# A change to a kernel

A Trainium2 kernel in raw Bass. Each change is traced through the code before it is run; then its result is given, and at the end why.

## The inputs

From the reference program:

~~~python
D_MODEL = 1024
BATCH = 1
SEQ = 256
DEPTH = 1
CHUNK = 64
RET_HEADS = 4
RET_DK = 128
RET_DV = 256
RET_QK_WIDTH = RET_HEADS * RET_DK
RET_V_WIDTH = RET_HEADS * RET_DV
LRU_WIDTH = 1024
LRU_BLOCKS = 4
LRU_BLOCK = LRU_WIDTH // LRU_BLOCKS
LRU_CONV = 4
LRU_C = 8.0
LRU_MIN_RAD = 0.9
LRU_MAX_RAD = 0.999
D_FF = 3 * D_MODEL
FFN_CONV = 3
ROPE_BASE = 10000.0
RMS_EPS = 1e-6
GN_EPS = 1e-6
IN_SIZES = (RET_QK_WIDTH, RET_QK_WIDTH, RET_V_WIDTH, RET_V_WIDTH,
            LRU_WIDTH, LRU_WIDTH, D_MODEL, D_MODEL)
D_IN = sum(IN_SIZES)
SPLIT_POINTS = tuple(sum(IN_SIZES[:i + 1]) for i in range(len(IN_SIZES) - 1))
DEPTH_2 = 2
D_MIX = D_MODEL
GLA_HEADS = 4
GLA_DV = 64
GLA_DK = GLA_DV // 2
GLA_GATE_RANK = 16
GLA_TAU = 16.0
GLA_CHUNK = 64
CONV_CH = D_MIX // 4
CONV_WIDTH = 31
SWA_Q_HEADS = 8
SWA_KV_HEADS = 2
SWA_HEAD_DIM = 64
SWA_WINDOW = 128
SWA_BLOCK = 128
D_FF_2 = 2816
LN_EPS = 1e-5
_drawn_inputs = setup_inputs
def setup_inputs(seed=0):
    out = dict(first_inputs(seed))
    for name, value in second_inputs(seed + 1).items():
        if name != "x":
            out[name + "_2"] = value
    return out
def setup_inputs(seed=0):
    import zlib
    import numpy as np
    out = dict(_drawn_inputs(seed))
    spreads = {}
    factors = {'merge_gate_b': 8.0,
     'ret_gn_w': 4.042,
     'lru_b_r': 52.164,
     'lru_b_i': 29.375,
     'ffn_conv_b': 2.881,
     'conv_ln_b_2': 3.617,
     'lru_conv_b': 3.187,
     'norm2_w': 2.786}
    for name, (base, spread) in spreads.items():
        noise = np.random.default_rng([zlib.crc32(name.encode()), seed]).standard_normal(out[name].shape)
        drawn = base * np.exp(spread * noise) if base else spread * noise
        out[name] = __import__('jax').numpy.asarray(drawn.astype(out[name].dtype))
    for name, factor in factors.items():
        out[name] = (out[name] * factor).astype(out[name].dtype)
    return out
~~~

## The kernel

This version passes the check below. Parts that the changes do not touch are left out, as marked.

~~~python
from contextlib import ExitStack
import numpy as np
import concourse.bass as bass
from concourse import mybir
F32 = mybir.dt.float32
F32R = mybir.dt.float32r
I32 = mybir.dt.int32
U8 = mybir.dt.uint8
ACT = mybir.ActivationFunctionType
ALU = mybir.AluOpType
AX = mybir.AxisListType.X
P = 128
# ... lines 13 to 15 left out
KT = D // P
UC = 256
FT = UC // P
NS = 3
# ... lines 20 to 23 left out
SWH, SWD = 8, 64
GH, GDK, GDV = 4, 32, 64
TAPS = 31
RING = 4
LEV = 8
RMS_EPS = 1e-6
# ... lines 30 to 37 left out
U1_OUT = 38
U1_UP = 42
U1_DOWN = U1_UP + NF1
U1_END = U1_DOWN + 12
# ... lines 42 to 52 left out
G1_UP = 44
# ... lines 54 to 65 left out
HELD = 3
SHARED = (20, 10)
SUM_TAPS = [(f, tap) for f in range(2) for tap in range(SHARED[f])]
SUM_AT = [n - f - 1 for n, (f, tap) in enumerate(SUM_TAPS)]
# ... lines 70 to 76 stand in the diff
    both, last = units[:-HELD], units[-HELD:]
    return [(c, t) for c in both for t in range(TT)] + [(c, t) for t in range(TT) for c in last]
def head_passes(units):
    first, both = units[:HELD], units[HELD:]
# ... lines 81 to 95 left out
(N_LRU, N_IN, N_UP1, N_F, N_L) = (-2, -1, 0, 1, 2)
# ... lines 97 to 100 left out
EARLY = 2
# ... lines 102 to 106 left out
VCOL = 128
# ... lines 108 to 111 left out
def tables():
# ... lines 113 to 121 left out
    half = (a[:, None] // 64 * 64 + np.arange(64)[None, :])
# ... lines 123 to 125 left out
        after = (a[:, None] > mid[None, :]) & (a[:, None] <= a[None, :])
        before = (a[:, None] > a[None, :]) & (a[:, None] <= mid[None, :])
# ... lines 128 to 141 left out
    names, at, parts = {}, 0, []
# ... lines 143 to 147 left out
    return names, np.concatenate(parts, axis=1), near.transpose(1, 0, 2).reshape(P, -1).astype(np.float32)
COLS, TABLE, MASKS = tables()
NKEEP = COLS["alibi"][1]
NFIRST = COLS["lev"][0]
def after(eng, s, n, e=0):
# ... lines 153 to 156 left out
def build(nc, io, out):
    with ExitStack() as ctx:
        def sb(name, shape, dt=F32, scope=ctx):
            return scope.enter_context(nc.sbuf_tensor(name, shape, dt))
        def sem(name):
            return ctx.enter_context(nc.semaphore(name))
        x_t = sb("x_t", [P, TT, D])
        hn = sb("hn", [P, KT, T])
        sq = sb("sq", [P, KT, T])
# ... lines 166 to 174 left out
        def a_tiles(stage):
            return operand_pair(a_pair, A_AT[stage])
# ... lines 177 to 180 left out
        raw = [sb(f"raw{s}", [P, KT, UC]) for s in range(NS)]
        w_hi = [sb(f"w_hi{s}", [P, KT, UC], F32R) for s in range(NS)]
        w_lo = [sb(f"w_lo{s}", [P, KT, UC], F32R) for s in range(NS)]
# ... lines 184 to 186 left out
        ident, means, headsel = const("ident"), const("means"), const("headsel")
        masks = sb("masks", [P, LEV - 1, 64], U8)
        vecs = sb("vecs", [P, 4, VCOL])
        var2, rstd2 = sb("var2", [P, 2]), sb("rstd2", [P, 2])
        var8, rstd8 = sb("var8", [P, 8]), sb("rstd8", [P, 8])
        ms4, mp2 = sb("ms4", [P, 4]), sb("mp2", [P, 2])
        var4, rs4 = sb("var4", [P, 4]), sb("rs4", [P, 4])
# ... lines 194 to 196 left out
        one = sb("one", [P, 1])
# ... lines 198 to 250 left out
        lg, qs, ca = (pt[:, a:a + 2 * n, :].rearrange("p (n b) i -> p n (b i)", b=2)
                      for a, n in ((0, 5), (10, 4), (18, 2)))
        tap_ring, tap_sum = hn, (hn[:, 7, :], hn[:, 6, :])
        ks, v_t = sq2[:, 0, :], sq2[:, 1, :]
        stream = [ctx.enter_context(nc.psum_tensor(f"stream{n}", [P, 512], F32)) for n in range(3)]
# ... lines 256 to 263 stand in the diff
        x_loaded, early_loaded = [sem(f"x_loaded{h}") for h in range(2)], [sem(f"early_loaded{n}") for n in range(2 * EARLY)]
        early_w_hi, early_w_split, early_hi_ready, early_split = (sem(n) for n in (
# ... lines 266 to 273 stand in the diff
        gain_loaded, x_added, y_squared, x_squared, xt_full, pair_gated, ht_full = (sem(n) for n in (
            "gain_loaded", "x_added", "y_squared", "x_squared", "xt_full", "pair_gated", "ht_full"))
        var8_ready, rstd8_ready = sem("var8_ready"), sem("rstd8_ready")
        op_ready, op_hi_ready, op_split = sem("op_ready"), sem("op_hi_ready"), sem("op_split")
        hb_ready = sem("hb_ready")
        th_ready, h_hi_ready, h_split, tap_ready, conv_done, csq_ready, cube_ready = (sem(n) for n in (
            "th_ready", "h_hi_ready", "h_split", "tap_ready", "conv_done", "csq_ready", "cube_ready"))
        ang_ready, trig_ready, rot_done, act_gate, lam_arg, lam_exp, lru_conv0, lru_act = (sem(n) for n in (
            "ang_ready", "trig_ready", "rot_done", "act_gate", "lam_arg", "lam_exp", "lru_conv0", "lru_act"))
        o_pair, o_sq, ge_sq, ge_cube, ge_th, ge_done, v_ready, sqrt_done = (sem(n) for n in (
            "o_pair", "o_sq", "ge_sq", "ge_cube", "ge_th", "ge_done", "v_ready", "sqrt_done"))
        ez_ready, lev_ready, e_ready, qe_ready, ke_ready, zeroed, gate_ready = (sem(n) for n in (
            "ez_ready", "lev_ready", "e_ready", "qe_ready", "ke_ready", "zeroed", "gate_ready"))
        half_done, pv_full, pt_full, pt_free = (sem(n) for n in ("half_done", "pv_full", "pt_full", "pt_free"))
# ... lines 288 to 320 left out
        def _(sp):
# ... lines 322 to 341 left out
            def pair(first, second):
# ... lines 343 to 430 left out
        def _(pool):
# ... lines 432 to 437 left out
            def inverse_root(to, of, n):
                done["root"] += 1
                pool.wait_ge(var_ready, done["root"])
                nc.gpsimd.tensor_tensor(to, of, mhalf[:, 0:1].broadcast_to([P, n]), ALU.pow).then_inc(rstd_ready, 1)
            def half_lo(c):
                s = c % NS
                pool.wait_ge(w_hi_ready, c + 1 - EARLY)
                nc.gpsimd.tensor_tensor(w_lo[s][:, 4:KT, :], raw[s][:, 4:KT, :], w_hi[s][:, 4:KT, :].bitcast(F32),
                                        ALU.subtract).then_inc(w_half_split, 1)
            def tile_roots(post, pre, up=None):
                for at in [0, 1] * post + [2, 3] * pre:
                    inverse_root(rs4[:, at:at + 1], var4[:, at:at + 1], 1)
                    if up is not None and at == 0:
                        half_lo(up + 1)
# ... lines 452 to 460 left out
            def angles(n):
# ... lines 462 to 472 left out
                for cn, base in ((c1, ang_t[:, 1, :]), (c2, r), (c3, r)):
                    plink(nc.gpsimd.tensor_scalar(ang_t[:, 3, :], ang_t[:, 2, :], -cn, None, ALU.mult))
# ... lines 475 to 490 stand in the diff
                g_mix = G1_END + GL * l
# ... lines 492 to 518 left out
        def _(act):
# ... lines 520 to 532 left out
            def hi(c):
                if c >= TOTAL_UNITS:
                    return
                s = c % NS
                act.wait_ge(raw_loaded[s], loads(c))
                if c >= NS:
                    act.wait_ge(unit_used, USED[c - NS])
                n = 16 if c in GATE_UNITS else UC
                nc.scalar.activation(w_hi[s][:, :, 0:n], raw[s][:, :, 0:n], ACT.Copy).then_inc(w_hi_ready, 1)
# ... lines 542 to 574 left out
            def operand_hi(dst, src, ready, used=0):
                act.wait_ge(*ready)
                if used:
                    act.wait_ge(unit_used, USED[used - 1])
                nc.scalar.activation(dst, src, ACT.Copy).then_inc(op_hi_ready, 1)
# ... lines 580 to 595 stand in the diff
            for k in range(2, 6):
                early_hi(k)
            early_w(0, 1)
            for k in range(6, KT):
                early_hi(k)
# ... lines 601 to 607 stand in the diff
                act.wait_ge(x_loaded[h], 16)
            for t in range(TT):
                nc.scalar.activation(x_scrap[:, t, :], x_t[:, t, :], ACT.Square,
                                     accum_out=ms2[:, t:t + 1]).then_inc(x_stat, 1)
            for u in range(4):
                if u != 1:
                    hi(u + 2)
                act.wait_ge(unit_used, USED[u])
# ... lines 616 to 618 left out
                nc.scalar.activation(qk_raw[:, 2 * u:2 * u + 2, :], pair2(stream[u % 3][:, :]), ACT.Copy).then_inc(group_evac, 1)
# ... lines 620 to 622 left out
            act.dma_start(masks_f32, io["masks"]).then_inc(late_loaded, 16)
            act.dma_start(keep[:, NFIRST:NKEEP], io["table"][:, NFIRST:NKEEP]).then_inc(late_loaded, 16)
# ... lines 625 to 630 stand in the diff
            nc.scalar.activation(cos2[:, :], ang[:, 1, :], ACT.Sin).then_inc(trig_ready, 1)
# ... lines 632 to 638 left out
            for k in range(KT):
                nc.scalar.activation(xc[:, k, :], xl[:, k, 3:3 + T], ACT.Identity,
                                     bias=vecs[:, 0, V1["lconv_b"] + k:V1["lconv_b"] + k + 1],
                                     scale=vecs[:, 0, V1["lconv_w"] + 24 + k:V1["lconv_w"] + 25 + k]).then_inc(lru_conv0, 1)
# ... lines 643 to 656 left out
            for n in range(8):
# ... lines 658 to 664 left out
                dst = la if n < 4 else i_gate
# ... lines 666 to 673 left out
            for n in range(8):
# ... lines 675 to 679 left out
                dst = ga if n < 4 else gb
# ... lines 681 to 685 left out
                if n == 0:
# ... lines 687 to 690 left out
                    nc.scalar.activation(a_sq[:, :, :], a_lru[:, :, :], ACT.Square).then_inc(lru_act, 1)
# ... lines 692 to 701 left out
            hi(U1_OUT + 2)
            hi(U1_OUT + 3)
            x_half_square(1, 0, 0)
# ... lines 705 to 714 stand in the diff
                nc.scalar.activation(h_hi[:, j, :], hb[:, j % 3, :], ACT.Copy).then_inc(h_hi_ready, 1)
# ... lines 716 to 718 left out
            for j in range(NF1):
                act.wait_ge(unit_used, USED[U1_UP + j])
# ... lines 721 to 775 left out
            def between(i, last, scale, group=None, col=None, next_scale=None):
                y_square(last, 0, 1, scale)
                if group is None:
                    y_square(last, 1, 1, scale)
                elif col:
                    hi(last + 1)
                    turned_hi(i, 0, group, col)
                    hi(last + 2)
                    y_square(last, 1, 1, scale)
                    hi(last + 3)
                    turned_hi(i, 1, group, col)
                    x_square(i, 0, next_scale)
                    x_square(i, 1, next_scale)
                else:
                    hi(last + 1)
                    turned_hi(i, 0, group, col, 0)
                    hi(last + 2)
                    turned_hi(i, 0, group, col, 1)
                    hi(last + 3)
                    y_square(last, 1, 1, scale)
                    x_square(i, 0, next_scale)
                    turned_hi(i, 1, group, col)
                    x_square(i, 1, next_scale)
# ... lines 799 to 902 left out
        def _(dve):
# ... lines 904 to 912 left out
            def lo(c):
                if c >= TOTAL_UNITS:
                    return
                dve.wait_ge(w_hi_ready, c + 1 - EARLY)
                n = 16 if c in GATE_UNITS else UC
                part(c, slice(0, 4 if c in POOL_UNITS else KT), n).then_inc(w_split, 1)
# ... lines 919 to 929 stand in the diff
                V.tensor_tensor(dst, src, hi_part.bitcast(F32), ALU.subtract).then_inc(op_split, 1)
# ... lines 931 to 934 left out
            def normalise(group, col):
                def lo_tile(k):
                    dve.wait_ge(a_hi_ready, k + 1)
                    V.tensor_tensor(a_lo[:, k, :], hn[:, k, :], a_hi[:, k, :].bitcast(F32),
                                    ALU.subtract).then_inc(a_split, 1)
# ... lines 940 to 959 left out
            def two_halves(at, t, squared, eps):
                dve.wait_ge(y_squared, squared)
                V.scalar_tensor_tensor(out=var4[:, at + t:at + t + 1], in0=ms4[:, 2 * t:2 * t + 1], scalar=eps,
                                       in1=ms4[:, 2 * t + 1:2 * t + 2], op0=ALU.add, op1=ALU.add).then_inc(var_ready, 1)
# ... lines 964 to 966 left out
            def add_half(c, t, n):
                dve.wait_ge(unit_used, DONE[c, t])
                V.tensor_tensor(halve(x_t, t, n), halve(x_t, t, n), y_bank(t, n), ALU.add).then_inc(x_added, 1)
            def gained(t, n, squared):
                dve.wait_ge(y_squared, squared)
                return mark(V.tensor_tensor(halve(y_gain, t, n), y_bank(t, n), gain[:, 512 * n:512 * n + 512], ALU.mult))
# ... lines 973 to 978 left out
            def half_log1p(dst, s, s2, e):
# ... lines 980 to 986 left out
                link(V.scalar_tensor_tensor(out=dst, in0=dst, scalar=1.0, in1=s, op0=ALU.add, op1=ALU.mult))
            def early_lo(k):
                dve.wait_ge(early_hi_ready, k // 2 * 2 + 2)
                V.scalar_tensor_tensor(out=e_lo[:, k, :], in0=psm[:, k // 2, k % 2 * T:k % 2 * T + T],
                                       scalar=vecs[:, 0, V1["norm1"] + k:V1["norm1"] + k + 1],
                                       in1=e_hi[:, k, :].bitcast(F32), op0=ALU.mult, op1=ALU.subtract).then_inc(early_split, 1)
            def early_w(c, h):
                dve.wait_ge(early_w_hi, 2 * c + h + 1)
# ... lines 995 to 1003 stand in the diff
            for k in range(2, 6):
# ... lines 1005 to 1010 left out
            dve.wait_ge(x_stat, TT)
            V.tensor_scalar(var2[:, :], ms2[:, :], 1 / D, RMS_EPS, ALU.mult, ALU.add).then_inc(var_ready, 1)
            lo(2)
            lo(3)
            inv_rms(PS7_N0)
# ... lines 1016 to 1021 stand in the diff
            dve.wait_ge(group_evac, 4)
            def over_tiles(ap):
                return ap.rearrange("p (o n) -> p o n", o=1).broadcast_to([P, KT, T])
            for n in range(4):
# ... lines 1026 to 1028 left out
                elif n == 1:
                    rot1 = mark(V.tensor_tensor(qk_sw[:, :, :], qk_sw[:, :, :], over_tiles(sin2[:, :]), ALU.mult))
# ... lines 1031 to 1039 stand in the diff
                    m = slice(n - 1, n + 1)
                    for t in range(TT):
# ... lines 1042 to 1143 left out
            for n in range(8):
                lo(U1_GATES + n + 2)
                dve.wait_ge(act_gate, 20 + 2 * n + 2)
                dst = (ga if n < 4 else gb)[:, 2 * (n % 4):2 * (n % 4) + 2, :]
# ... lines 1148 to 1166 left out
            for n in range(4):
# ... lines 1168 to 1176 left out
                dst = ga[:, 2 * n:2 * n + 2, :]
                V.tensor_tensor(dst, dst, pair2(stream[g % 3][:, :]), ALU.mult).then_inc(group_evac, 1)
            for n in range(4):
# ... lines 1180 to 1182 left out
                dst, acc = gb[:, 2 * n:2 * n + 2, :], ga[:, 2 * n:2 * n + 2, :]
                V.tensor_tensor(dst, dst, pair2(stream[g % 3][:, :]), ALU.mult).then_inc(group_evac, 1)
                dve.wait_ge(group_evac, g + 1)
                V.tensor_tensor(acc, acc, dst, ALU.add).then_inc(op_ready, 1)
# ... lines 1187 to 1192 left out
            def scaled(t):
                dve.wait_ge(rstd_ready, root_count(N_UP1, False, t))
                for h in range(2):
                    V.tensor_scalar(halve(y_gain, t, h), halve(x_t, t, h), rs4[:, 2 + t:3 + t], None, ALU.mult).then_inc(x_ready, 1)
            add_half(U1_OUT + 2, 0, 0)
            add_half(U1_OUT + 3, 0, 1)
# ... lines 1199 to 1206 stand in the diff
            turned_lo(N_UP1, 1, 0, V1["norm2"])
            lo(U1_UP + 1)
            lo(U1_UP + 2)
            def hidden_lo(j):
                dve.wait_ge(h_hi_ready, j + 1)
                V.tensor_tensor(h_lo[:, j, :], hb[:, j % 3, :], h_hi[:, j, :].bitcast(F32), ALU.subtract).then_inc(h_split, 1)
# ... lines 1213 to 1259 left out
            lo(U1_END)
            turned_lo(N_F, 0, 2, 0, 0)
# ... lines 1262 to 1268 stand in the diff
            next_variance(N_F, 1, 4 * RMS_EPS)
            def ffn(c0, f, i):
# ... lines 1271 to 1277 left out
                def pair_lo(g):
                    dve.wait_ge(h_hi_ready, NF1 + NG * f + g + 1)
                    V.tensor_tensor(h_lo[:, 2 * g:2 * g + 2, :], pair2(h_bank(g)), h_hi[:, 2 * g:2 * g + 2, :].bitcast(F32),
                                    ALU.subtract).then_inc(h_split, 1)
# ... lines 1282 to 1303 left out
            def between(i, last, at, group=None, col=None, next_eps=None):
                squared = y_squares(i)
                two_halves(0, 0, squared + 3, 4 * RMS_EPS)
                at[0].append(gained(0, 1, squared + 3))
                residual(i, 0, at[0])
                def second():
                    two_halves(0, 1, squared + 4, 4 * RMS_EPS)
                    at[1].append(gained(1, 1, squared + 4))
                if group is None:
                    second()
                    residual(i, 1, at[1])
                elif col:
                    lo(last + 1)
                    turned_lo(i, 0, group, col)
# ... lines 1318 to 1333 stand in the diff
                    next_variance(i, 1, next_eps)
            b_hi, b_lo = b_tiles(B_MIX)
            for l in range(LAYERS):
                c0, g0 = U1_END + UL * l, G1_END + GL * l
# ... lines 1338 to 1382 left out
                def read_pair(n, dst, scale):
# ... lines 1384 to 1392 stand in the diff
                    for n in range(2):
# ... lines 1394 to 1436 left out
                read_pair(5, sq2[:, :, :], 1.0)
                conv(0, 2)
                gla_scores(1)
                read_pair(6, qs[:, 0:2, :], SWD ** -0.5)
# ... lines 1441 to 1448 stand in the diff
                softmax_shift(1)
# ... lines 1450 to 1455 left out
                V.tensor_scalar(var8[:, :], psm[:, 3, 0:8], RMS_EPS, None, ALU.add).then_inc(var8_ready, 1)
# ... lines 1457 to 1486 left out
                V.tensor_tensor(yc[:, :, :], yc[:, :, :], over2(cbank[:, T:2 * T]), ALU.subtract).then_inc(centred, 1)
                lo(cm + 11)
                dve.wait_ge(stat_full, st0 + ST_CVAR + 1)
                V.tensor_scalar(var2[:, :], cbank[:, 0:2], LN_EPS, None, ALU.add).then_inc(centred_var, 1)
# ... lines 1491 to 1494 left out
                link(ins)
# ... lines 1496 to 1503 stand in the diff
                operand_lo(b_lo[:, 2:4, :], hn[:, 2:4, :], b_hi[:, 2:4, :])
                part(cm + 12, slice(4, KT)).then_inc(w_split, 1)
                i, last, squared = N_L + 3 * l + 1, cm + 12, y_squares(N_L + 3 * l + 1)
                dve.wait_ge(gain_loaded, 16 * i)
                at = [[gained(0, 0, squared + 1)]]
                two_halves(0, 0, squared + 2, RMS_EPS)
                at[0].append(gained(0, 1, squared + 2))
                residual(i, 0, at[0])
                lo(last + 1)
# ... lines 1513 to 1523 stand in the diff
                next_variance(i, 1, 4 * RMS_EPS)
# ... lines 1525 to 1530 left out
        def _(pe):
# ... lines 1532 to 1535 left out
            def split_unit(c):
                pe.wait_ge(w_split, c + 1)
# ... lines 1538 to 1555 left out
            def token_major(s, dst, col, width, at, begin, a_hi, a_lo, tiles=range(TT), ready=None):
                for t in tiles:
                    to = dst[:, at + t * width:at + t * width + width]
                    tok = slice(t * P, t * P + P)
                    for k in range(KT):
                        w = slice(col, col + width)
                        if ready:
                            ready(k)
                        mm(to, a_hi[:, k, tok], w_hi[s][:, k, w], begin and t == 0 and k == 0, False)
# ... lines 1565 to 1571 stand in the diff
                for n, k in enumerate(ks):
                    if n == 2 and c in POOL_UNITS:
                        pe.wait_ge(w_half_split, POOL_UNITS.index(c) + 1)
                    if ready:
                        ready(k)
                    begin, end = first and n == 0, last and n == len(ks) - 1
# ... lines 1578 to 1588 stand in the diff
                    cols = slice(512 * n, 512 * n + 512)
# ... lines 1590 to 1595 stand in the diff
                        if n + j == 2:
                            end_pass(ins, c, t)
                        elif last and (n, j) == (0, 1):
                            ins.then_inc(half_done, 1)
                        if between[2 * n + j]:
                            between[2 * n + j]()
            def spin(bank, n):
                for _ in range(n):
                    mm(bank[:, 0:P], ident, ident, True, True)
            def turn(i, t, src):
                for bank, ks in xt_parts(t):
                    pe.wait_ge(x_ready, x_count(i, t, ks[0] // 4))
# ... lines 1608 to 1613 left out
            def a_ready(i, t):
                return lambda k: pe.wait_ge(a_split, KT + 2 * KT * i + KT * t + k + 1)
            def inverse_rms(rstd):
# ... lines 1617 to 1626 stand in the diff
                    for t in range(TT):
                        at = (k % 2) * T + t * P
                        ins = nc.tensor.transpose(psm[:, k // 2, at:at + P], x_t[:, t, k * P:k * P + P], ident)
                    if k % 2:
                        ins.then_inc(x_turned, 1)
                spin(stream[1], 4)
            def early_unit(c, middle=None):
                to, h, l = stream[c], w_hi[c], w_lo[c]
                for k in range(KT):
                    if k == 0:
                        pe.wait_ge(early_w_split, c + 1)
                    if k == KT // 2:
                        if middle:
                            middle()
                        split_unit(c)
                    pe.wait_ge(early_split, k + 1)
                    for f in range(2):
                        at, n = slice(f * T, f * T + T), slice(f * P, f * P + P)
# ... lines 1645 to 1651 left out
            def project(c, g, bank, hi_t, lo_t, ready=None, between=None):
                split_unit(c)
                bank_free(g)
                feature_major(c % NS, bank, BOTH[0:1], hi_t, lo_t, True, False, ready=ready)
                if between:
                    between()
                end_pass(feature_major(c % NS, bank, BOTH[1:2], hi_t, lo_t, False, True), c)
            for u in range(8):
                if u < EARLY:
                    early_unit(u, norm_roots if u else None)
                elif u < 4:
                    project(u, u, stream[u % 3], e_hi, e_lo)
# ... lines 1664 to 1671 stand in the diff
                if u == 4:
                    pe.wait_ge(ps7_free, PS7_SINK)
# ... lines 1674 to 1683 stand in the diff
                for t in range(TT):
                    for h in range(HEADS):
                        ins = mm(ps7[:, 4 * t + h:4 * t + h + 1], sq[:, 2 * h, t * P:t * P + P], means[:, 1:2],
# ... lines 1687 to 1735 left out
            for c, t in tail_passes(range(U1_OUT, U1_UP)):
                n, m = WIDE_ORDER[c - U1_OUT]
                if (c, t) == (U1_UP - 1, 1):
# ... lines 1739 to 1751 stand in the diff
                    first, last = (c - c0) % 6 == 0, (c - c0) % 6 == 5
                    if (c, t) == (c0 + 11, 1) and next_turn:
                        next_turn()
                    ks = range(4 * kg, min(4 * kg + 4, nf))
                    if (n, t) == (0, 0):
                        pe.wait_ge(h_split, split(ks[-1]))
# ... lines 1758 to 1770 left out
            def ffn(c0, f, i, next_turn):
                a_hi, a_lo = a_tiles(i - 1)
                def second_tile():
                    if i == N_L:
                        spin(psm[:, 0, :], 1)
                    turn(i - 1, 1, x_t)
                    if i == N_L:
                        spin(ps7, 1)
                for c, t in head_passes(range(c0, c0 + NF2)):
                    j = c - c0
                    g, m = j // 2, j % 2
# ... lines 1782 to 1788 stand in the diff
                down(c0 + NF2, NF2, lambda k: NF1 + NG * f + k // 2 + 1, f, next_turn)
            for l in range(LAYERS):
                c0, g0 = U1_END + UL * l, G1_END + GL * l
# ... lines 1792 to 1821 left out
                def window_scores(b):
# ... lines 1823 to 1825 left out
                    for n in range(4):
                        half, j = n % 2, 2 * b + n // 2
                        part = slice(SWD * half, SWD * half + SWD)
# ... lines 1829 to 1922 left out
                for t in range(TT):
                    for h in range(GH):
                        part, at, v = value(h)
                        mm(gla_out[part, at + t * P:at + t * P + P], vg[0:64, t, v], s_gla[0:64, t, h, :], h < 2 and t == 0, False)
                for h in range(GH):
                    part, at, v = value(h)
# ... lines 1929 to 1932 left out
                for t in range(TT):
                    for h in range(GH):
                        part, at, v = value(h)
# ... lines 1936 to 1947 left out
                def window_out():
                    for h in range(SWH):
                        f, part = h // 2, slice(SWD * (h % 2), SWD * (h % 2) + SWD)
                        half, j = h // 4, h % 4
# ... lines 1952 to 1965 left out
                for f in range(2):
                    for t in range(TT):
                        for h in range(2):
                            at, part = 4 * t + 2 * f + h, slice(GDV * h, GDV * h + GDV)
# ... lines 1970 to 1994 left out
                conv_steps = {(0, 0): conv_mean, (0, 3): conv_variance, (1, 3): conv_root}
                for step, (c, t) in enumerate(tail_passes(range(cm + 9, cm + 13))):
                    m = MIX_ROWS[c - cm - 9]
# ... lines 1998 to 2004 stand in the diff
    from concourse.bass_utils import run_bass_kernel_spmd as run
    def rows(name, *index):
        return np.asarray(inputs[name])[index].reshape(-1, P)
    vec_rows = np.zeros((P, 4, VCOL), np.float32)
# ... lines 2009 to 2022 left out
    sink = np.asarray(inputs["swa_sinks_2"]).reshape(LAYERS, 2, 2, 2).transpose(0, 2, 3, 1).reshape(LAYERS, 1, 8)
    diag = np.zeros((P, LAYERS, 32, P), np.float32)
    for tap, slot in zip(range(SHARED[1], TAPS), TAP_SLOT):
# ... lines 2026 to 2032 stand in the diff
    for name in ("x", "positions", "w_in", "w_ret_o", "lru_w_r", "lru_w_i", "w_lru_o", "w_out", "ffn_w_up", "ffn_w_down",
                 "ffn_w_gate_2", "ffn_w_up_2", "ffn_w_down_2", "w_in_2", "w_out_2", "norm_f_w", "norm_g_2"):
        sent[name] = np.ascontiguousarray(inputs[name])
    nc = bacc.Bacc("TRN2", target_bir_lowering=False, num_devices=1)
    io = {name: nc.dram_tensor(f"in_{name}", a.shape, mybir.dt.from_np(a.dtype), kind="ExternalInput").ap()
# ... lines 2038 to 2042 left out
~~~

## The check

Each version is built for the chip and then run in the instruction-level simulator with its race detector on. The run must end, and the outputs must be finite and agree with the reference within bounds. A version can fail by a data race, a semaphore race, a deadlock, NaN or inf, wrong values, a read of memory that it has not written, or a refusal by the build. The simulator fills memory that was never written with NaN and refuses most reads of bytes that still belong to an earlier tile.

## Change 1, to the kernel above

~~~diff
--- before.py
+++ after.py
@@ -70,7 +70,7 @@
 N_SUMS, RING_N = len(SUM_TAPS) - sum(n > 0 for n in SHARED), 6
 DVE_N, PE_N = TAPS - SHARED[0], TAPS - SHARED[1]
 FF_UNITS = [U1_END] + [U1_END + UL * l + n for l in range(LAYERS) for n in (UL_UP_B, UL)][:-1]
-POOL_UNITS = [c + 1 for c in FF_UNITS]
+POOL_UNITS = [U1_UP] + [c + 1 for c in FF_UNITS]
 GATE_UNITS = [U1_END + UL * l + UL_MIX + 1 for l in range(LAYERS)]
 TAP_SLOT = (0, 1, 2, 3, 16, 17, 18, 19, *range(4, 16), *range(20, 31))
 def tail_passes(units):
@@ -256,8 +256,8 @@
         psm = ctx.enter_context(nc.psum_tensor("psm", [P, 4, 512], F32))
         ps7 = ctx.enter_context(nc.psum_tensor("ps7", [P, 512], F32))
         raw_loaded = [sem(f"raw_loaded{s}") for s in range(NS)]
-        w_hi_ready, w_split, w_half_split, unit_used = (sem(n) for n in (
-            "w_hi_ready", "w_split", "w_half_split", "unit_used"))
+        w_hi_ready, w_split, w_half_split, last_half, unit_used = (sem(n) for n in (
+            "w_hi_ready", "w_split", "w_half_split", "last_half", "unit_used"))
         rg_done, group_evac = sem("rg_done"), sem("group_evac")
         psm_full, psm_free, ps7_full, ps7_free, stat_full = (sem(n) for n in (
             "psm_full", "psm_free", "ps7_full", "ps7_free", "stat_full"))
@@ -266,8 +266,7 @@
             "early_w_hi", "early_w_split", "early_hi_ready", "early_split"))
         ident_loaded, first_loaded, vecs_loaded, small_loaded, late_loaded = (sem(n) for n in (
             "ident_loaded", "first_loaded", "vecs_loaded", "small_loaded", "late_loaded"))
-        x_turned, x_stat, vecs_turned, vecs_ready, out_stored = (sem(n) for n in (
-            "x_turned", "x_stat", "vecs_turned", "vecs_ready", "out_stored"))
+        x_turned, x_stat, out_stored = (sem(n) for n in ("x_turned", "x_stat", "out_stored"))
         pool_init, dve_chain, act_chain, pool_chain = (sem(n) for n in ("pool_init", "dve_chain", "act_chain", "pool_chain"))
         x_ready, var_ready, rstd_ready, normed, a_hi_ready, a_split = (sem(n) for n in (
             "x_ready", "var_ready", "rstd_ready", "normed", "a_hi_ready", "a_split"))
@@ -475,16 +474,18 @@
                     plink(nc.gpsimd.tensor_tensor(r, base, ang_t[:, 3, :], ALU.add))
                 plink(nc.gpsimd.tensor_scalar(r, r, offset, 3.1415925, ALU.add, ALU.min))
                 nc.gpsimd.tensor_scalar(r, r, -3.1415925, None, ALU.max).then_inc(ang_ready, 1)
+            inverse_root(rstd2[:, :], var2[:, :], 2)
             pool.wait_ge(ident_loaded, 16)
             pool.wait_ge(small_loaded, 16 * N_SMALL)
             angles(0)
-            inverse_root(rstd2[:, :], var2[:, :], 2)
             angles(1)
             pool.wait_ge(o_sq, 1)
             halves = sq[:, :, :].rearrange("p (h d) n -> p h d n", d=2)
             nc.gpsimd.tensor_tensor(halves[:, :, 0, :], halves[:, :, 0, :], halves[:, :, 1, :], ALU.add).then_inc(o_pair, 1)
             power_heads(8)
-            tile_roots(False, True)
+            inverse_root(rs4[:, 2:3], var4[:, 2:3], 1)
+            half_lo(U1_UP)
+            inverse_root(rs4[:, 3:4], var4[:, 3:4], 1)
             tile_roots(True, True, U1_END)
             for l in range(LAYERS):
                 tile_roots(True, True)
@@ -580,16 +581,17 @@
             def op(n):
                 return op_ready, n
             def early_hi(k):
-                act.wait_ge(vecs_ready, 1)
+                act.wait_ge(first_loaded, 16)
                 act.wait_ge(x_turned, k // 2 + 1)
                 nc.scalar.activation(e_hi[:, k, :], psm[:, k // 2, k % 2 * T:k % 2 * T + T], ACT.Identity,
                                      scale=vecs[:, 0, V1["norm1"] + k:V1["norm1"] + k + 1]).then_inc(early_hi_ready, 1)
             def early_w(c, h):
                 act.wait_ge(early_loaded[2 * c + h], 16)
                 nc.scalar.activation(w_hi[c][:, 4 * h:4 * h + 4, :], raw[c][:, 4 * h:4 * h + 4, :], ACT.Copy).then_inc(early_w_hi, 1)
-            staged = sq[:, 0:2, :].rearrange("p a b -> p (a b)")
             act.dma_start(keep[:, 0:NFIRST], io["table"][:, 0:NFIRST]).then_inc(ident_loaded, 16)
-            act.dma_start(staged[:, 0:VCOL], io["vec_rows"][:, 0:VCOL]).then_inc(first_loaded, 16)
+            act.dma_start(vecs[:, 0, :], io["vec_cols"][:, 0, :]).then_inc(first_loaded, 16)
+            act.wait_ge(pool_init, 4)
+            nc.scalar.activation(mp2[:, 0:1], one[:, 0:1], ACT.Square)
             for k in range(2):
                 early_hi(k)
             early_w(0, 0)
@@ -601,7 +603,7 @@
             act.dma_start(pos_i, io["positions"].broadcast_to([P, T])).then_inc(small_loaded, 16)
             act.dma_start(sink_row[:, :], io["sink_row"]).then_inc(small_loaded, 16)
             act.dma_start(w2aug[:, :, :].rearrange("p l n -> p (l n)"), io["gate2"]).then_inc(small_loaded, 16)
-            act.dma_start(staged[:, VCOL:4 * VCOL], io["vec_rows"][:, VCOL:4 * VCOL]).then_inc(vecs_loaded, 16)
+            act.dma_start(vecs[:, 1:4, :], io["vec_cols"][:, 1:4, :]).then_inc(vecs_loaded, 16)
             early_w(1, 0)
             early_w(1, 1)
             for h in range(2):
@@ -625,6 +627,7 @@
             act.wait_ge(a_split, KT)
             act.dma_start(hn[:, 0:6, :].rearrange("p k n -> p (k n)"),
                           io["table"][:, COLS["ret"][0]:COLS["ret"][1]]).then_inc(late_loaded, 16)
+            act.wait_ge(vecs_loaded, 16)
             act.wait_ge(ang_ready, 1)
             nc.scalar.activation(sin2[:, :], ang[:, 0, :], ACT.Sin, scale=const("sgn")).then_inc(trig_ready, 1)
             act.wait_ge(ang_ready, 2)
@@ -705,10 +708,10 @@
             x_half_square(2, 0, 1)
             hi(U1_UP)
             turned_hi(N_UP1, 0, 0, V1["norm2"])
-            hi(U1_UP + 1)
             x_half_square(3, 1, 0)
             x_half_square(4, 1, 1)
             turned_hi(N_UP1, 1, 0, V1["norm2"])
+            hi(U1_UP + 1)
             hi(U1_UP + 2)
             def hidden_hi(j):
                 act.wait_ge(group_evac, G1_UP + j + 1)
@@ -919,11 +922,6 @@
             def part(c, ks, n=UC):
                 s = c % NS
                 return V.tensor_tensor(w_lo[s][:, ks, 0:n], raw[s][:, ks, 0:n], w_hi[s][:, ks, 0:n].bitcast(F32), ALU.subtract)
-            def lo_around(c, work):
-                dve.wait_ge(w_hi_ready, c + 1 - EARLY)
-                part(c, slice(0, 4))
-                work()
-                part(c, slice(4, KT)).then_inc(w_split, 1)
             def operand_lo(dst, src, hi_part):
                 count["op_lo"] += 1
                 dve.wait_ge(op_hi_ready, count["op_lo"])
@@ -995,9 +993,7 @@
                 half = slice(4 * h, 4 * h + 4)
                 V.tensor_tensor(w_lo[c][:, half, :], raw[c][:, half, :], w_hi[c][:, half, :].bitcast(F32),
                                 ALU.subtract).then_inc(w_split if h else early_w_split, 1)
-            dve.wait_ge(vecs_turned, 1)
-            V.tensor_copy(vecs[:, 0, :], stream[2][:, 0:VCOL]).then_inc(vecs_ready, 1)
-            dve.wait_ge(vecs_ready, 1)
+            dve.wait_ge(first_loaded, 16)
             for k in range(2):
                 early_lo(k)
             early_w(0, 0)
@@ -1016,6 +1012,7 @@
             normalise(0, V1["norm1"])
             lo(4)
             lo(5)
+            dve.wait_ge(vecs_loaded, 16)
             dve.wait_ge(trig_ready, 2)
             V.tensor_tensor(cos2[:, :], cos2[:, :], rb[:, :], ALU.mult)
             link(V.tensor_tensor(sin2[:, :], sin2[:, :], rb[:, :], ALU.mult))
@@ -1031,9 +1028,6 @@
                 elif n == 2:
                     dve.wait_ge(dve_chain, rot1)
                     V.tensor_tensor(qk_rot[:, :, :], qk_raw, qk_sw[:, :, :], ALU.add).then_inc(rot_done, 1)
-                if n == 0:
-                    dve.wait_ge(vecs_turned, 2)
-                    V.tensor_copy(vecs[:, 1:4, :], psm[:, 1, 0:3 * VCOL].rearrange("p (g c) -> p g c", g=3)).then_inc(vecs_ready, 1)
                 lo(u + 2)
                 if n % 2:
                     dve.wait_ge(unit_used, USED[u])
@@ -1199,8 +1193,8 @@
             two_halves(2, 0, 2, RMS_EPS)
             scaled(0)
             lo(U1_UP)
+            add_half(U1_OUT + 2, 1, 0)
             turned_lo(N_UP1, 0, 0, V1["norm2"])
-            add_half(U1_OUT + 2, 1, 0)
             add_half(U1_OUT + 3, 1, 1)
             two_halves(2, 1, 4, RMS_EPS)
             scaled(1)
@@ -1262,7 +1256,8 @@
             lo(U1_END + 1)
             turned_lo(N_F, 0, 2, 0, 1)
             add_half(U1_END - 1, 1, 1)
-            lo_around(U1_END + 2, lambda: two_halves(0, 1, 8, RMS_EPS))
+            lo(U1_END + 2)
+            two_halves(0, 1, 8, RMS_EPS)
             final_norm(1)
             next_variance(N_F, 0, 4 * RMS_EPS)
             turned_lo(N_F, 1, 2, 0)
@@ -1318,16 +1313,17 @@
                     second()
                     residual(i, 1, at[1])
                     turned_lo(i, 1, group, col)
+                    lo(last + 2)
                     next_variance(i, 0, next_eps)
                     next_variance(i, 1, next_eps)
-                    lo(last + 2)
                     lo(last + 3)
                 else:
                     lo(last + 1)
                     turned_lo(i, 0, group, col, 0)
                     lo(last + 2)
                     turned_lo(i, 0, group, col, 1)
-                    lo_around(last + 3, second)
+                    lo(last + 3)
+                    second()
                     residual(i, 1, at[1])
                     next_variance(i, 0, next_eps)
                     turned_lo(i, 1, group, col)
@@ -1384,9 +1380,11 @@
                     dve.wait_ge(unit_used, USED[cm + n])
                     V.scalar_tensor_tensor(out=dst, in0=pair2(bank(n)[:, :]), scalar=scale, in1=over2(rb[:, :]),
                                            op0=ALU.mult, op1=ALU.mult).then_inc(group_evac, 1)
-                def softmax_shift(b):
+                def softmax_shift(b, between=None):
                     dve.wait_ge(psm_free, psm0 + PSM_SWA + b + 1)
                     V.tensor_reduce(mx[:, 0, 8 * b:8 * b + 4], ss[:, 4 * b:4 * b + 4, 0:2 * P + 1], AX, ALU.max)
+                    if between:
+                        between()
                     link(V.tensor_reduce(mx[:, 0, 8 * b + 4:8 * b + 8], ss[:, 4 * b:4 * b + 4, 2 * P + 1:3 * P + 2], AX, ALU.max))
                     V.tensor_scalar(mx_half(3, b), mx_half(0, b), -1.0, None, ALU.mult).then_inc(ss_ready, 1)
                 def sink_columns():
@@ -1441,8 +1439,7 @@
                 lo(cm + 8)
                 conv(2, 4)
                 window_scores(0)
-                softmax_shift(0)
-                read_pair(7, qs[:, 2:4, :], SWD ** -0.5)
+                softmax_shift(0, lambda: read_pair(7, qs[:, 2:4, :], SWD ** -0.5))
                 lo(cm + 9)
                 conv(4, 6)
                 window_scores(1)
@@ -1496,8 +1493,8 @@
                 for f in range(2):
                     ins = V.tensor_scalar(yc[:, f, :], yc[:, f, :], vec("ln_b", f), 0.5, ALU.add, ALU.mult)
                 ins.then_inc(silu_in, 1)
-                dve.wait_ge(w_hi_ready, cm + 13 - EARLY)
-                part(cm + 12, slice(0, 4))
+                dve.wait_ge(w_hi_ready, cm + 13)
+                part(cm + 12, slice(0, 4)).then_inc(last_half, 1)
                 dve.wait_ge(silu_th, l + 1)
                 V.scalar_tensor_tensor(out=hn[:, 2:4, :], in0=th2[:, :, :], scalar=1.0, in1=yc[:, :, :],
                                        op0=ALU.add, op1=ALU.mult).then_inc(op_ready, 1)
@@ -1513,11 +1510,10 @@
                 turned_lo(i, 0, group, 32, 0)
                 lo(last + 2)
                 turned_lo(i, 0, group, 32, 1)
+                lo(last + 3)
                 at.append([gained(1, 0, squared + 3)])
-                def second():
-                    two_halves(0, 1, squared + 4, RMS_EPS)
-                    at[1].append(gained(1, 1, squared + 4))
-                lo_around(last + 3, second)
+                two_halves(0, 1, squared + 4, RMS_EPS)
+                at[1].append(gained(1, 1, squared + 4))
                 residual(i, 1, at[1])
                 next_variance(i, 0, 4 * RMS_EPS)
                 turned_lo(i, 1, group, 32)
@@ -1565,7 +1561,7 @@
                         mm(to, a_lo[:, k, tok], w_hi[s][:, k, w], False, False)
                         ins = mm(to, a_hi[:, k, tok], w_lo[s][:, k, w], False, t == TT - 1 and k == KT - 1)
                 return ins
-            def wide_pass(c, t, dst, hi_t, lo_t, ks, first, last, ready=None, between=None):
+            def wide_pass(c, t, dst, hi_t, lo_t, ks, first, last, ready=None):
                 split_unit(c)
                 tok = slice(t * P, t * P + P)
                 h, l = wide(w_hi[c % NS]), wide(w_lo[c % NS])
@@ -1578,11 +1574,12 @@
                     mm(dst, hi_t[:, k, tok], h[:, n, :], begin, False)
                     mm(dst, hi_t[:, k, tok], l[:, n, :], False, False)
                     ins = mm(dst, lo_t[:, k, tok], h[:, n, :], False, end)
-                    if between and n == 1:
-                        between()
                 end_pass(ins, c, t)
-            def deep_pass(c, t, hi_t, lo_t, ks, first, last, ready, between):
-                split_unit(c)
+            def deep_pass(c, t, hi_t, lo_t, ks, first, last, ready, between, half=0):
+                if half:
+                    pe.wait_ge(last_half, half)
+                else:
+                    split_unit(c)
                 tok = slice(t * P, t * P + P)
                 h, l = deep(w_hi[c % NS]), deep(w_lo[c % NS])
                 for n in range(2):
@@ -1590,6 +1587,8 @@
                     for j, k in enumerate(ks):
                         if (n, t) == (0, 0):
                             ready(k)
+                        if half and n == 0 and j == 1:
+                            split_unit(c)
                         mm(y_bank(t, n), hi_t[:, k, tok], h[:, j, cols], first and j == 0, False)
                         mm(y_bank(t, n), hi_t[:, k, tok], l[:, j, cols], False, False)
                         ins = mm(y_bank(t, n), lo_t[:, k, tok], h[:, j, cols], False, last and j == 1)
@@ -1617,10 +1616,7 @@
                 for t in range(TT):
                     ins = mm(ps7[:, T + t * P:T + t * P + P], rstd[:, t:t + 1].broadcast_to([P, P]), ident, t == 0, t == 1)
                 ins.then_inc(ps7_full, 1)
-            staged = sq[:, 0:2, :].rearrange("p a (b c) -> p (a b) c", b=2)
             pe.wait_ge(ident_loaded, 16)
-            pe.wait_ge(first_loaded, 16)
-            nc.tensor.transpose(stream[2][:, 0:P], staged[:, 0, :], ident).then_inc(vecs_turned, 1)
             for h in range(2):
                 pe.wait_ge(x_loaded[h], 16)
                 for k in range(4 * h, 4 * h + 4):
@@ -1664,8 +1660,6 @@
                 else:
                     if u == 4:
                         pe.wait_ge(a_split, KT)
-                    if u == 6:
-                        pe.wait_ge(vecs_ready, 2)
                     n, m = divmod(u - 4, 2)
                     for t in range(TT):
                         wide_pass(u, t, y_bank(t, n), a_hi, a_lo, range(4 * m, 4 * m + 4), m == 0, m == 1)
@@ -1674,10 +1668,6 @@
                     pe.wait_ge(pool_init, 2)
                     pe.wait_ge(small_loaded, 16 * N_SMALL)
                     mm(ps7[:, 0:LAYERS * 16], ones_row[:, :], sink_row[:, :], True, True).then_inc(ps7_full, 1)
-                    pe.wait_ge(vecs_loaded, 16)
-                    for n in range(3):
-                        ins = nc.tensor.transpose(psm[:, 1, n * P:n * P + P], staged[:, n + 1, :], ident)
-                    ins.then_inc(vecs_turned, 1)
             def head_variance():
                 pe.wait_ge(ps7_free, PS7_1)
                 pe.wait_ge(o_pair, 1)
@@ -1739,13 +1729,16 @@
                     turn(N_UP1, 0, y_gain)
                 wide_pass(c, t, y_bank(t, n), *b_tiles(B_OUT), range(4 * m, 4 * m + 4), m == 0, m == 1,
                           out_ready if (n, t) == (0, 0) else None)
-            spin(psm[:, 0, :], 14)
+            spin(psm[:, 0, :], 11)
             turn(N_UP1, 1, y_gain)
             a_ready(N_UP1, 0)(KT - 1)
             spin(ps7, 1)
+            def first_ready(k):
+                a_ready(N_UP1, 1)(k)
+                if k == KT // 2:
+                    pe.wait_ge(w_half_split, 1)
             for j in range(NF1):
-                project(U1_UP + j, G1_UP + j, stream[(G1_UP + j) % 3], *a_tiles(N_UP1),
-                        a_ready(N_UP1, 1) if j == 0 else None)
+                project(U1_UP + j, G1_UP + j, stream[(G1_UP + j) % 3], *a_tiles(N_UP1), first_ready if j == 0 else None)
             def down(c0, nf, split, f, next_turn):
                 for c, t in tail_passes(range(c0, c0 + 12)):
                     n, kg = (c - c0) // 6, DOWN_KG[(c - c0) // 6][(c - c0) % 6]
@@ -1782,7 +1775,9 @@
                     if g > 1 and m == 0:
                         pe.wait_ge(pair_gated, NF2 * f + 2 * (g - 2) + t + 1)
                     wide_pass(c, t, up_bank(g, t)[:, :], a_hi, a_lo, range(4 * m, 4 * m + 4), m == 0, m == 1,
-                              a_ready(i - 1, t) if j < 2 else None, second_tile if (j, t) == (2, 0) else None)
+                              a_ready(i - 1, t) if j < 2 else None)
+                    if (j, t) == (2, 0):
+                        second_tile()
                     if (m, t) == (0, 1) and g and g % 2 == 0:
                         turn_hidden(f, g - 2)
                         turn_hidden(f, g - 1)
@@ -1998,7 +1993,7 @@
                     if (c, t) == (cm + 12, 1):
                         turn(i + 1, 0, x_t)
                     deep_pass(c, t, b_hi, b_lo, range(2 * m, 2 * m + 2), c == cm + 9, c == cm + 12, branch_ready,
-                              {n: conv_steps.get((step, n)) for n in range(4)})
+                              {n: conv_steps.get((step, n)) for n in range(4)}, l + 1 if c == cm + 12 else 0)
                 ffn(c0 + UL_UP_B, 2 * l + 1, i + 2, (lambda: turn(i + 2, 0, x_t)) if l < LAYERS - 1 else None)
 def kernel(**inputs):
     import concourse.bacc as bacc
@@ -2026,7 +2021,7 @@
         diag[np.arange(P), :, slot, np.arange(P)] = np.asarray(inputs["conv_w_2"])[:, tap, P:].T
     sent = {
         "conv_diag": diag,
-        "table": TABLE, "masks": MASKS, "vec_rows": vec_rows.reshape(P, -1),
+        "table": TABLE, "masks": MASKS, "vec_cols": np.ascontiguousarray(vec_rows.transpose(2, 1, 0)),
         "gate2": np.ascontiguousarray(gate2.transpose(1, 0, 2)).reshape(17, -1),
         "sink_row": np.ascontiguousarray(np.concatenate([sink, sink], axis=-1)).reshape(1, -1),
     }
~~~

### Trace

1. The diff, in order.
 - `POOL_UNITS` gains `U1_UP` at index 0.
 - New semaphore `last_half`. `vecs_turned` and `vecs_ready` go.
 - Pool: the `rstd2` root moves ahead of `angles(0)`; `half_lo(U1_UP)` goes between the roots of `rs4[:, 2:3]` and `rs4[:, 3:4]`.
 - ACT: `vecs` is filled by DMA from `vec_cols`, waits become `first_loaded` and `vecs_loaded`, and an activation into `mp2` is added. `hi(U1_UP + 1)` moves later.
 - DVE: `lo_around` goes and plain `lo` calls replace it; the `vecs` copies go; one `add_half` and one `lo(last + 2)` move; `softmax_shift` takes a callback.
 - DVE, mix tail: the wait becomes `w_hi_ready, cm + 13`, and the half part increments `last_half`.
 - PE: `wide_pass` loses `between`; `deep_pass` gets `half`; vector transposes go; a `first_ready` callback; 11 spins for 14; `second_tile()` after its pass.
 - Host: `vec_cols` replaces `vec_rows`.

2. Does the new `vecs` layout hold the same numbers? Formerly row r, group g, column c was transposed on PE into `vecs[c, g, r]`. Now `vec_rows.transpose(2, 1, 0)` has element [c, g, r], and `vecs[:, 0, :]` takes `[:, 0, :]`: [128, 128] on each side. The DMAs go straight from DRAM to SBUF, 16 per completion. `early_hi` and the first DVE use wait `first_loaded` 16. Groups 1 to 3 are covered by `vecs_loaded` 16 on ACT before the `Sin` calls and on DVE before the `cos2` product. The layout agrees.

3. Is the added `nc.scalar.activation(mp2[:, 0:1], one[:, 0:1], ACT.Square)` sound? It reads `one` after `pool_init` 4. The memsets that feed `pool_init` are left out, as are later writers of `mp2`; no printed line shows a conflict. SBUF to SBUF is a legal ScalarE form.

4. Do Pool roots still meet the right `var_ready` counts? `inverse_root` counts calls. The `rstd2` root is still call 1, then `power_heads(8)`, then `rs4` columns 2 and 3 in the order that `tile_roots(False, True)` gave. Counts agree.

5. Is `U1_UP` split in full before PE reads it? DVE `lo(U1_UP)` now does k 0 to 3 and raises `w_split`; Pool `half_lo(U1_UP)` does k 4 to 7 and raises `w_half_split` to 1. PE's `first_ready` waits `w_half_split` 1 at k == 4, for j == 0. `project` passes `ready` to the first feature half only, but the second is later on the same queue. For the FF units, `POOL_UNITS.index(c) + 1` shifts by one, matching the extra increment. The reload of the raw slot is issued by left-out `sp` lines. Closed as far as printed.

6. Can Pool stall on `half_lo(U1_UP)` between the two roots? It waits `w_hi_ready` U1_UP − 1, raised by `hi(U1_UP)`, which ACT issues before the second tile's squares. That needs `USED[U1_OUT + 1]`, whose second pass precedes the turns. No cycle is seen.

7. Does the moved `add_half(U1_OUT + 2, 1, 0)` change `x_added` order? The order remains (+2,0), (+3,0), (+2,1), (+3,1). `scaled(0)` is already issued, so PE's `turn(N_UP1, 0, y_gain)` does not wait behind the new place. Closed.

8. Does `softmax_shift(0, ...)` lose an order? The callback's `read_pair(7)` sits between two reductions into disjoint columns of `mx`; `link` still follows the second. `read_pair` waits `USED[cm + 7]`; PE's place for that unit is left out, so the step ends at printed lines.

9. What value can `w_hi_ready` have at `dve.wait_ge(w_hi_ready, cm + 13)`? Each `hi(c)` adds one, and the early units 0 and 1 raise `early_w_hi` instead. So `hi(2)` gives 1, and `hi(c)` gives c + 1 − 2, as `lo` and `half_lo` both wait: `c + 1 - EARLY`. After `hi(cm + 12)` the value is cm + 11. The wait wants cm + 13, which is `hi(cm + 14)` done. The former line wanted cm + 11.

10. Could ACT run ahead to `hi(cm + 14)`? `hi(c)` holds `act.wait_ge(unit_used, USED[c - NS])` with NS = 3. So `hi(cm + 13)` needs `USED[cm + 10]`, and `hi(cm + 14)` needs `USED[cm + 11]`. The slots are the same ones: (cm + 13) % 3 equals (cm + 10) % 3, so USED must count every PE pass on unit cm + 10.

11. In which order does PE take those passes? `tail_passes(range(cm + 9, cm + 13))` with HELD = 3 gives both = [cm + 9], last = [cm + 10, cm + 11, cm + 12]. The list is (cm+9,0), (cm+9,1), (cm+10,0), (cm+11,0), (cm+12,0), (cm+10,1), (cm+11,1), (cm+12,1). Unit cm + 10 is finished only at the sixth pass, cm + 11 at the seventh. The fifth, (cm+12,0), comes before both.

12. What does the fifth pass need? `deep_pass` gets `half = l + 1`, so it begins `pe.wait_ge(last_half, half)`: 1 for l = 0. The sole printed increment is `part(cm + 12, slice(0, 4)).then_inc(last_half, 1)`, directly after the DVE wait on cm + 13. The PE queue keeps matmuls in program order, as the Trainium skill states, so the sixth pass cannot go round the blocked fifth.

13. Close the ring for l = 0. DVE waits `w_hi_ready` cm + 13; ACT, at `hi(cm + 13)`, waits `USED[cm + 10]`; PE, at pass (cm+12,0), waits `last_half` 1; DVE gives that only after its wait. Does another line raise `w_hi_ready`? Only `hi` is seen to, and an extra would break the `c + 1 - EARLY` count used everywhere. The DVE, a strict FIFO, cannot issue `operand_lo`, or the rest of unit cm + 12, first either. The ring holds on every schedule.

14. The remaining places: `lo_around` replaced by `lo` ends with the same `w_split` increment and count; in the mix branch `lo(last + 3)` takes `between`'s usual wait. `second_tile()` after `end_pass` only delays the turn. None of these fails earlier on printed lines.

15. Weighing: layout, Pool counts and half-splits close on their lines. The wait for cm + 13 in the mix tail asks for weights two units beyond the one being split, and those need PE passes that sit behind the wait's own result. The forecast is that DVE, ACT and PE wait on each other for ever in the first layer's mix tail.

Verdict before the run: it deadlocks (chance of passing: 3 in 100).

### Result

The version deadlocked.

~~~text
DeadlockException: Deadlock detected!
simulate(): machine quiescent with 22 timeline(s) still parked — deadlock:
  core 0 I-1004: parked on SemWait { wait: SyncWait { sync_type: semaphore, id: 138, ant_name: Some("var_ready"), wait_mode: sem_ge_imm, wait_value: Some(12), wait_reg: None }, receive_overhead_ns: 35 }
  core 0 I-10784: parked on SemWait { wait: SyncWait { sync_type: semaphore, id: 106, ant_name: Some("last_half"), wait_mode: sem_ge_imm, wait_value: Some(1), wait_reg: None }, receive_overhead_ns: 12 }
  core 0 I-2220: parked on SemWait { wait: SyncWait { sync_type: semaphore, id: 152, ant_name: Some("op_ready"), wait_mode: sem_ge_imm, wait_value: Some(9), wait_reg: None }, receive_overhead_ns: 8 }
[cut]
~~~

## Trying a fix

Steps 9 to 13 found it. I-10784 is PE's `last_half` wait for 1 in pass (cm+12,0). I-2220, at `op_ready` 9, is likely ACT before `hi(cm + 13)`, starved behind the same DVE wait, as likely is `var_ready` 12. The message is cut; `- EARLY` must return.

~~~diff
--- before.py
+++ after.py
@@ -1494,5 +1494,5 @@
                     ins = V.tensor_scalar(yc[:, f, :], yc[:, f, :], vec("ln_b", f), 0.5, ALU.add, ALU.mult)
                 ins.then_inc(silu_in, 1)
-                dve.wait_ge(w_hi_ready, cm + 13)
+                dve.wait_ge(w_hi_ready, cm + 13 - EARLY)
                 part(cm + 12, slice(0, 4)).then_inc(last_half, 1)
                 dve.wait_ge(silu_th, l + 1)
~~~

`hi(cm + 12)` brings `w_hi_ready` to cm + 11, which is now the count awaited, so DVE can raise `last_half` and go on to `op_ready`. PE still takes `split_unit` before the second half of the unit, so the early start stays ordered. The remaining risk is a fault behind the deadlock: the reload of a slot whose upper half Pool splits, or the moved `read_pair`, both resting on left-out lines. Passing is likely. Chance of passing: 92 in 100.

The patched version passed the check.

The run confirms that with `cm + 13 - EARLY` the patched version ends with correct values in the simulator; it was not run on a chip. The patch cures the cycle and takes back only the edit to that one wait: `last_half` still releases the pass before the whole unit is split. The other printed waits on `w_hi_ready` already carry `- EARLY`. That ACT and Pool were the parked waiters of `op_ready` and `var_ready` remains a guess at left-out lines.

## Why change 1 failed

A wait on a shared count may ask only for increments that can come without the waiter's own later signals. The count comes from `hi(c)`, which adds one per unit from unit 2 on, with `EARLY = 2`. Before the change the line carried `- EARLY` and asked for no unit beyond cm + 12, the one being split.

A chip would hang too (not run): the hang page of the Trainium skill names unsatisfiable semaphore waits as a cause.

The trace in hindsight. The forecast of a deadlock was right. Steps 9 to 12 decided it: the value cm + 11, the pass order and the `last_half` increment recount correctly.

Step 13 is likely false in one link: "ACT, at `hi(cm + 13)`, waits `USED[cm + 10]`". The message shows a wait on `op_ready`, and the printed `act.wait_ge(*ready)` with `op(n)` makes ACT the likely waiter. That closes a shorter ring through DVE's later `op_ready`; the ring through `USED[cm + 11]` holds as well.

Steps 3, 5 and 8 rested partly on left-out lines. The patched version keeps those edits and passed the check, so no fault showed there in the simulator, but no run tested any of them alone.

To carry over. When a wait on a counting semaphore is edited, recompute the count from its increments, including units that signal elsewhere, then check whether every increment it now demands can come without a signal that the waiter gives only after the wait. A slot whose release lies behind such a signal is one case, and an operand made by the waiter itself is another.
